# A change to a kernel

A Trainium2 kernel in raw Bass. Each change is traced through the code before it is run; then its result is given, and at the end why.

## The inputs

From the reference program:

~~~python
D_MODEL = 1024
BATCH = 1
SEQ = 1024
DEPTH = 1
PLE_DIM = 256
EPS = 1e-6
RG_WIDTH = 512
RG_BLOCKS = 8
RG_BLOCK_DIM = RG_WIDTH // RG_BLOCKS
RG_CONV = 4
RG_C = 8.0
FOX_HEADS = 8
FOX_HEAD_DIM = 64
FOX_WIDTH = FOX_HEADS * FOX_HEAD_DIM
FOX_QBLOCK = 128
FOX_F_BIAS = 3.0
ML_HEADS = 4
ML_HEAD_DIM = 128
ML_WIDTH = ML_HEADS * ML_HEAD_DIM
ML_CHUNK = 128
ML_F_BIAS = 3.0
MIX_WIDTH = RG_WIDTH + FOX_WIDTH + ML_WIDTH
IN_SIZES = (RG_WIDTH, RG_WIDTH,
            FOX_WIDTH, FOX_WIDTH, FOX_WIDTH, FOX_HEADS, FOX_WIDTH,
            ML_WIDTH, ML_WIDTH, ML_WIDTH, ML_HEADS, ML_HEADS, ML_WIDTH, ML_WIDTH)
IN_WIDTH = sum(IN_SIZES)
kernel_name = "hybrid_rglru_fox_mlstm_parallel_heads"
_drawn_inputs = setup_inputs
def setup_inputs(seed: int = 0) -> dict:
    key = jax.random.key(seed)
    ks = jax.random.split(key, 20)
    def nrm(k, shape, scale):
        return scale * jax.random.normal(k, shape, jnp.float32)
    u = jax.random.uniform(ks[10], (DEPTH, RG_WIDTH), jnp.float32, minval=0.9, maxval=0.999)
    a0 = u ** (1.0 / RG_C)
    rg_lambda = jnp.log(a0) - jnp.log1p(-a0)
    return {
        "x": nrm(ks[0], (BATCH, SEQ, D_MODEL), 1.0),
        "p": nrm(ks[1], (DEPTH, BATCH, SEQ, PLE_DIM), 1.0),
        "norm_g": 1.0 + nrm(ks[2], (DEPTH, D_MODEL), 0.02),
        "w_in": nrm(ks[3], (DEPTH, D_MODEL, IN_WIDTH), D_MODEL ** -0.5),
        "rg_conv_w": nrm(ks[4], (DEPTH, RG_CONV, RG_WIDTH), RG_CONV ** -0.5),
        "rg_conv_b": nrm(ks[5], (DEPTH, RG_WIDTH), 0.01),
        "rg_wa": nrm(ks[6], (DEPTH, RG_BLOCKS, RG_BLOCK_DIM, RG_BLOCK_DIM), RG_BLOCK_DIM ** -0.5),
        "rg_ba": nrm(ks[7], (DEPTH, RG_WIDTH), 0.01),
        "rg_wx": nrm(ks[8], (DEPTH, RG_BLOCKS, RG_BLOCK_DIM, RG_BLOCK_DIM), RG_BLOCK_DIM ** -0.5),
        "rg_bx": nrm(ks[9], (DEPTH, RG_WIDTH), 0.01),
        "rg_lambda": rg_lambda,
        "fox_b_f": FOX_F_BIAS + nrm(ks[11], (DEPTH, FOX_HEADS), 0.5),
        "fox_q_g": 1.0 + nrm(ks[12], (DEPTH, FOX_HEAD_DIM), 0.02),
        "fox_k_g": 1.0 + nrm(ks[13], (DEPTH, FOX_HEAD_DIM), 0.02),
        "ml_b_i": nrm(ks[14], (DEPTH, ML_HEADS), 0.5),
        "ml_b_f": ML_F_BIAS + nrm(ks[15], (DEPTH, ML_HEADS), 0.5),
        "w_out": nrm(ks[16], (DEPTH, MIX_WIDTH, D_MODEL), (MIX_WIDTH ** -0.5) * ((2 * DEPTH) ** -0.5)),
        "ple_norm_g": 1.0 + nrm(ks[17], (DEPTH, D_MODEL), 0.02),
        "w_ple_gate": nrm(ks[18], (DEPTH, D_MODEL, D_MODEL), D_MODEL ** -0.5),
        "w_ple": nrm(ks[19], (DEPTH, PLE_DIM, D_MODEL), 0.5 * PLE_DIM ** -0.5),
    }
def setup_inputs(seed=0):
    import zlib
    import numpy as np
    out = dict(_drawn_inputs(seed))
    spreads = {}
    factors = {'rg_conv_b': 4.632,
     'rg_ba': 64.0,
     'rg_bx': 64.0,
     'fox_b_f': 25.064,
     'fox_q_g': 8.0,
     'fox_k_g': 8.0,
     'ml_b_f': 21.477,
     'ple_norm_g': 64.0}
    for name, (base, spread) in spreads.items():
        noise = np.random.default_rng([zlib.crc32(name.encode()), seed]).standard_normal(out[name].shape)
        drawn = base * np.exp(spread * noise) if base else spread * noise
        out[name] = __import__('jax').numpy.asarray(drawn.astype(out[name].dtype))
    for name, factor in factors.items():
        out[name] = (out[name] * factor).astype(out[name].dtype)
    return out
~~~

## The kernel

This version passes the check below. Parts that the changes do not touch are left out, as marked.

~~~python
from contextlib import ExitStack
import concourse.bass as bass
from concourse import mybir
ALU = mybir.AluOpType
ACT = mybir.ActivationFunctionType
AX_X = mybir.AxisListType.X
F32 = mybir.dt.float32
FR = mybir.dt.float32r
P = 128
S = 1024
D = 1024
KD = D // P
HALF = 512
SB = S // P
PLE = 256
KP = PLE // P
EPS = 1e-6
KB = 1024
RG_W, FOX_W, ML_W = 512, 512, 512
FOX_H, FOX_D = 8, 64
ML_H = 4
CH = 128
NC = S // CH
CV = 130
RG_C = 8.0
NEG = -3.0e38
C_RX, C_RG = 0, 512
C_FQ, C_FK, C_FV, C_FF, C_FG = 1024, 1536, 2048, 2560, 2568
C_MQ, C_MK, C_MV, C_MI, C_MF, C_MO, C_MG = 3080, 3592, 4104, 4616, 4620, 4624, 5136
UNIT = {
    None: [],
    "F": [(C_FQ, 0), (C_FK, 1), (C_FV, 0), (C_FG, 1)],
    "M": [(C_MQ, 0), (C_MK, 1), (C_MV, 2), (C_MO, 0), (C_MG, 1)],
    "R": [(C_RX, 0), (C_RG, 1)],
}
TURNS = 4
FIRST = {None: 0, "F": 1, "M": 1 + 4 * 4, "R": 1 + 4 * 4 + 4 * 5}
BEFORE = {"F": 0, "M": 4, "R": 8}
FOX_ROW = RG_W // P
def spread(total, weights):
    return [total * sum(weights[:n + 1]) // sum(weights) for n in range(len(weights))]
FOX_WEIGHTS = [1, 1, 1, 1, 3, 3, 3, 3] * 2
FOX_EARLY = [1, 1, 2, 2]
FOX_LEAD = 32
PARAMS = 13
FA, FD = 13, 8
MA, MD = 16, 21
RA, RD = 9, 11
def ngroups(t):
    return sum(i % SB // 4 + 1 for i in range(t))
def uses(kind, turn, b):
    slot = UNIT[kind][b][1]
    n = 0
    for k in "FMR":
        mine = sum(1 for _, s in UNIT[k] if s == slot)
        if k == kind:
            return n + mine * turn + sum(1 for _, s in UNIT[k][:b + 1] if s == slot)
        n += mine * TURNS
def hybrid(nc, x, p, norm_g, w_in, conv_w, conv_b, wa, ba, wx, bx, lam, fox_b_f, q_g, k_g, ml_b_i, ml_b_f,
           w_out, ple_g, w_gate, w_ple, out):
    ctx = ExitStack()
    with ctx:
        BASE = 16512
        top = nc.sbuf_usable_end
        arena = ctx.enter_context(nc.sbuf_tensor("arena", [P, (top - BASE - 96) // 4], F32))
        def at(name, shape, dt, off):
            size = 4
            for n in shape[1:]:
                size *= n
            assert BASE + off + size <= top, (name, off, size)
            return nc.alloc_sbuf_tensor_at(name, shape, dt, offset=BASE + off)
        def sem(name):
            return ctx.enter_context(nc.semaphore(name))
# ... lines 74 to 79 left out
        Y = 100 * KB
        yt = at("yt", [P, 12, S], F32, Y)
        Y1, Y2, Y0 = Y, Y + 16 * KB, Y + 32 * KB
        C = Y + 48 * KB
# ... lines 84 to 88 left out
        prm = at("prm", [P, 96], F32, C + 2560)
# ... lines 90 to 92 left out
        SC = C + 4096
        zst = [at(f"zst{i}", [P, S], F32, SC + 4 * KB * i) for i in range(5)]
# ... lines 95 to 112 left out
        qb = [at(f"qb{i}", [P, S], FR, Y0 + (8 + 4 * i) * KB) for i in range(2)]
# ... lines 114 to 121 left out
        SM = S1 + 32 * KB
# ... lines 123 to 140 left out
        xc, tr, ti, tt, l1, l2, tg = [at(n, [P, S], F32, S1 + 4 * KB * i) for i, n in
                                      enumerate(("xc", "tr", "ti", "tt", "l1", "l2", "tg"))]
        wad = at("wad", [P, 2, P], F32, S1 + 28 * KB)
        rcol = at("rcol", [P, 8], F32, S1 + 35 * KB + 256)
# ... lines 145 to 159 left out
        ps = [ctx.enter_context(nc.psum_tensor(f"ps{i}", [P, 2 * HALF], F32)) for i in range(4)]
        pz = [ps[0][:, 0:HALF], ps[0][:, HALF:]]
        p_s = [ps[1], ps[2]]
        p_t, p_o = ps[3][:, 0:HALF], ps[3][:, HALF:]
        c_dram = nc.dram_tensor("c_scratch", [FOX_H, 2, S], F32).ap()
        g_dram = nc.dram_tensor("g_scratch", [ML_H, S], F32).ap()
        wl_dram = nc.dram_tensor("wl_scratch", [ML_H, NC], F32).ap()
# ... lines 167 to 177 left out
        s_z, s_ze = sem("z_half_done"), sem("z_half_saved")
        s_ga, s_gd, s_gm = sem("gate_act"), sem("gate_dve"), sem("gate_memsets")
# ... lines 180 to 185 left out
        s_on, s_ck = sem("fox_ones_ready"), sem("fox_c_loaded")
# ... lines 187 to 192 left out
        s_unit = sem("unit_finished")
# ... lines 194 to 200 left out
        s_ra, s_rd, s_rg, s_rw = sem("rg_act"), sem("rg_dve"), sem("rg_gates"), sem("rg_weights_loaded")
# ... lines 202 to 212 left out
        def blocks(kind, turn):
            n = len(UNIT[kind])
            return [(FIRST[kind] + n * turn + b, slot, c0 + P * turn) for b, (c0, slot) in enumerate(UNIT[kind])]
# ... lines 216 to 223 left out
                def col(c, n, src):
                    sp.dma_start(prm[:, c:c + n], src.rearrange("l (k p) -> (l p) k", p=P)).then_inc(s_par, 16)
# ... lines 226 to 241 left out
            def load_blocks(kind, turn):
                for b, (B, slot, col) in enumerate(blocks(kind, turn)):
                    if not (isinstance(B, int) and B < 3):
                        sp.wait_ge(s_ws, B - 2)
                    sp.dma_start(wraw[slot][:, :, :], w_cols[:, :, bass.ds(col, P)]).then_inc(s_wd[slot], 16)
# ... lines 247 to 250 left out
            def load_rows(src, n):
                for b in range(2):
                    if not isinstance(n, int) or n:
                        sp.wait_ge(s_ow, 2 * n + b - 1)
                    sp.dma_start(raw[b][:, :], src(b)).then_inc(s_od[b], 16)
# ... lines 256 to 304 left out
            def clear_rows():
                g.wait_ge(s_xT, 16)
                g.memset(rw[:, :], 0.0).then_inc(s_gm, 1)
                for h in range(2):
                    g.memset(qb[h][:, :].bitcast(F32), 0.0).then_inc(s_gm, 1)
                    g.memset(kb[h][:, :].bitcast(F32), 0.0).then_inc(s_gm, 1)
            def split(kind, turn):
                for b, (B, slot, _) in enumerate(blocks(kind, turn)):
                    g.wait_ge(s_wd[slot], 16 * uses(kind, turn, b))
                    if not (isinstance(B, int) and B < 3):
                        g.wait_ge(s_z, 2 * (B - 1))
                    g.tensor_tensor(tick[:, 2:3], tick[:, 0:1], tick[:, 1:2], ALU.add)
                    g.tensor_copy(wh[slot][:, :, :], wraw[slot][:, :, :]).then_inc(s_wh, 1)
                    g.wait_ge(s_wh, B)
                    g.tensor_tensor(wl[slot][:, :, :], wraw[slot][:, :, :], wh[slot][:, :, :],
                                    ALU.subtract).then_inc(s_ws, 1)
                    if isinstance(B, int) and B == 2:
                        clear_rows()
# ... lines 323 to 327 left out
        def _(pe):
            mm = nc.tensor.matmul
            def z_steps(kind, turn):
                for b, (B, slot, _) in enumerate(blocks(kind, turn)):
                    for half in range(2):
                        if half == 0:
                            pe.wait_ge(s_ws, B)
                        pe.wait_ge(s_ze, 2 * B + half - 1)
                        for k in range(KD):
                            cs = slice(half * HALF, (half + 1) * HALF)
                            mm(pz[half], wh[slot][:, k, :], uh[:, k, cs], start=(k == 0), stop=False)
                            mm(pz[half], wh[slot][:, k, :], ul[:, k, cs], start=False, stop=False)
                            last = mm(pz[half], wl[slot][:, k, :], uh[:, k, cs], start=False, stop=(k == KD - 1))
                            if k == KD - 1:
                                last.then_inc(s_z, 1)
                            yield
            def run(steps, n):
                for _ in range(n):
                    if next(steps, 0) == 0:
                        break
# ... lines 348 to 452 left out
            def mlstm(m, kind, turn):
# ... lines 454 to 457 left out
                run(steps, 4)
                pe.wait_ge(s_unit, 4 + m + 1)
                pe.wait_ge(s_md, MD * m + 1)
                for half in range(2):
# ... lines 462 to 484 left out
                for c in range(NC):
# ... lines 486 to 493 left out
                    if c < NC - 1:
                        o = p_s[1][:, (c % 2) * HALF:][:, 0:CV]
                        mm(o, kwh[:, c, :], vh2[:, c, :], start=True, stop=False)
                        mm(o, kwh[:, c, :], vl2[:, c, :], start=False, stop=False)
                        mm(o, kwl[:, c, :], vh2[:, c, :], start=False, stop=True).then_inc(s_mu, 1)
                    if c == 0:
                        pe.wait_ge(s_md, MD * m + 15)
# ... lines 501 to 504 left out
                    mm(o, sch[:, cs], vl2[:, c, :], start=False, stop=False)
                    mm(o, scl[:, cs], vh2[:, c, :], start=False, stop=True).then_inc(s_mx2, 1)
                    run(steps, todo // 2)
                    if c:
                        pe.wait_ge(s_mcl, (NC - 1) * m + c)
                        if c > 1:
                            pe.wait_ge(s_mt, NC * m + c - 1)
                    o = (p_t, p_o)[c % 2][:, 0:CV]
                    mm(o, qth[:, cs], chi[c % 2][:, :], start=True, stop=False)
                    mm(o, qth[:, cs], clo[c % 2][:, :], start=False, stop=False)
                    mm(o, qtl[:, cs], chi[c % 2][:, :], start=False, stop=True).then_inc(s_mi, 1)
                    run(steps, todo - todo // 2)
                pe.wait_ge(s_md, MD * m + 21)
                for i in range(NC):
                    last = nc.tensor.transpose(p_s[0][:, i * P:(i + 1) * P], hn[:, i, 0:P], ident[:, :])
                last.then_inc(s_mht, 1)
                run(steps, 100)
            def rglru(r, kind, turn):
                steps = z_steps(kind, turn)
                run(steps, 12)
                pe.wait_ge(s_unit, 8 + r + 1)
                pe.wait_ge(s_rw, 64 * (r + 1))
                pe.wait_ge(s_rd, RD * r + 4)
                for gate in range(2):
                    for half in range(2):
                        cs = slice(half * HALF, (half + 1) * HALF)
                        last = mm(p_s[gate][:, cs], wad[:, gate, :], xc[:, cs], start=True, stop=True)
                    last.then_inc(s_rg, 1)
                run(steps, 100)
            with pe.Fori(0, TURNS - 1) as a:
                fox(a, "F", a + 1)
            fox(TURNS - 1, "M", 0)
            with pe.Fori(0, TURNS - 1) as a:
                mlstm(a, "M", a + 1)
            mlstm(TURNS - 1, "R", 0)
            with pe.Fori(0, TURNS - 1) as a:
                rglru(a, "R", a + 1)
            rglru(TURNS - 1, None, 0)
            def row_block(grp, n, b):
                first, final = isinstance(n, int) and n == 0, isinstance(n, int) and n == 11
                if grp == 0:
                    pe.wait_ge(s_ow, n + 1)
                pe.wait_ge(s_yl, n + (12 * grp + 1))
                for i in range(4):
                    if first and grp == 0:
                        if i == 0:
                            pe.wait_ge(s_ze, 90)
                        if i == 1:
                            pe.wait_ge(s_ra, RA * (TURNS - 1) + 4)
                    if first and grp == 1:
                        pe.wait_ge(s_h, i + 1)
                    sl = slice(i * P, (i + 1) * P)
                    for dh in range(2):
                        cs = slice(dh * HALF, (dh + 1) * HALF)
                        o = ps[i][:, cs]
                        w_hi, w_lo = [wo[:, bass.ds(n, 1), j, cs].rearrange("p o d -> p (o d)") for j in range(2)]
                        mm(o, ysh[b][:, sl], w_hi, start=first, stop=False)
                        mm(o, ysh[b][:, sl], w_lo, start=False, stop=False)
                        last = mm(o, ysl[b][:, sl], w_hi, start=False, stop=final)
                    if final and i < 3:
                        last.then_inc(s_ob, 1)
                last.then_inc(s_om, 1)
            for grp in range(2):
                row_block(grp, 0, 0)
                row_block(grp, 1, 1)
                with pe.Fori(1, 5) as n:
                    row_block(grp, 2 * n, 0)
# ... lines 572 to 574 left out
            def h_transposes(i):
                if i == 0:
                    pe.wait_ge(s_h, 6)
                    pe.wait_ge(s_pp, 16)
                else:
                    pe.wait_ge(s_ql, i)
                for k in range(KD):
                    nc.tensor.transpose(ps[1][:, k * P:(k + 1) * P], ht[:, i, k * P:(k + 1) * P], ident[:, :])
                for k in range(KP):
                    last = nc.tensor.transpose(ps[0][:, k * P:(k + 1) * P], praw[:, i, k * P:(k + 1) * P], ident[:, :])
                last.then_inc(s_qt, 1)
# ... lines 586 to 607 left out
        def _(act):
# ... lines 609 to 612 left out
            for i in range(SB):
# ... lines 614 to 618 left out
                act.wait_ge(s_ssq, i + 1)
                af(r, r, ACT.Ln, bias=prm[:, 52:53], scale=1.0 / D).then_inc(s_ln, 1)
                act.wait_ge(s_ln, i + 1)
                af(r, r, ACT.Exp, scale=-0.5).then_inc(s_rstd, 1)
                if i == 4:
                    act.wait_ge(s_ng, 16)
# ... lines 625 to 633 left out
            af(maskr[:, :], maskf[:, :], ACT.Copy).then_inc(s_cc, 1)
            af(prm[:, 76:80], prm[:, 44:48], ACT.Abs).then_inc(s_lam0, 1)
            act.wait_ge(s_lam0, 1)
            af(prm[:, 56:60], prm[:, 76:80], ACT.Exp, scale=-1.0).then_inc(s_lam, 1)
            act.wait_ge(s_pc, 3)
            af(prm[:, 64:68], prm[:, 60:64], ACT.Ln).then_inc(s_lam, 1)
            act.wait_ge(s_gb, 48)
            act.wait_ge(s_xT, 16)
            for half in range(2):
                cs = slice(half * HALF, (half + 1) * HALF)
                act.wait_ge(s_z, half + 1)
                af(xb[0:96, cs], pz[half][0:96], ACT.Identity, bias=gcol[:, 0:1]).then_inc(s_ga, 1)
                af(ar[64:68, cs], pz[half][32:36], ACT.Copy).then_inc(s_ze, 1)
            act.wait_ge(s_ga, 2)
            af(ex[0:96, :], xb[0:96, :], ACT.Abs).then_inc(s_ga, 1)
            act.wait_ge(s_ga, 3)
            af(ex[0:96, :], ex[0:96, :], ACT.Exp, scale=-1.0).then_inc(s_ga, 1)
            act.wait_ge(s_ga, 4)
            af(ex[0:96, :], ex[0:96, :], ACT.Ln, bias=prm[0:96, 53:54]).then_inc(s_ga, 1)
            def save(kind, turn, upto, state, frees=None):
                while state[0] < upto // 8:
                    n = state[0]
                    b, half = n // 2, n % 2
                    B = FIRST[kind] + len(UNIT[kind]) * turn + b
                    act.wait_ge(s_z, 2 * B + half + 1)
                    if half == 0 and frees:
                        act.wait_ge(*frees[b])
                    af(zst[b][:, half * HALF:(half + 1) * HALF], pz[half], ACT.Copy).then_inc(s_ze, 1)
                    state[0] += 1
            st = [0]
            save("F", 0, 32, st)
            act.wait_ge(s_gm, 1)
            act.wait_ge(s_gd, 3)
            af(rw[0:4, :], ar[64:68, :], ACT.Copy).then_inc(s_ga, 1)
# ... lines 668 to 689 left out
            def fox(a, kind, turn):
# ... lines 691 to 700 left out
                for n in range(2):
                    act.wait_ge(s_ze, 2 * (FIRST["F"] + 4 * a + n) + 2)
                    af(pr[n][:, :], zst[n][:, :], ACT.Square).then_inc(s_fa, 1)
                act.wait_ge(s_ze, 2 * (FIRST["F"] + 4 * a + 3) + 2)
                af(og[:, :], zst[3][:, :], ACT.Tanh, scale=0.5).then_inc(s_fa, 1)
                for half in range(2):
                    act.wait_ge(s_vt, 2 * a + half + 1)
# ... lines 708 to 711 left out
                for n in range(2):
                    act.wait_ge(s_ms, 2 * a + n + 1)
                    af(rq[n][:, :], p_s[n][:, :], ACT.Ln, bias=prm[:, 52:53]).then_inc(s_fa, 1)
                for n in range(2):
                    act.wait_ge(s_fa, FA * a + 4 + n)
                    af(rq[n][:, :], rq[n][:, :], ACT.Exp, scale=-0.5).then_inc(s_fa, 1)
                act.wait_ge(s_fd, FD * a + 1)
                save(kind, turn, min(8, total), state, frees)
# ... lines 720 to 730 left out
                def probs(t):
                    h, i = t // SB, t % SB
                    n = (i + 1) * P
                    act.wait_ge(s_nm, 16 * a + t + 1)
                    if t >= 2:
                        act.wait_ge(s_pt, 24 * a + ngroups(t - 1))
                    af(pr[t % 2][:, 0:n], p_s[t % 2][:, 0:n], ACT.Exp, bias=sm[:, t % 2:t % 2 + 1],
                       accum_out=sm[:, 2 + t % 2:3 + t % 2]).then_inc(s_ex, 1)
                probs(0)
                for t in range(16):
# ... lines 741 to 754 left out
                    hi, lo = (slice(0, 64), slice(64, 128)) if h == 0 else (slice(64, 128), slice(0, 64))
                    af(oc[hi, :], p_o[lo, 0:2 * P], ACT.Copy).then_inc(s_oc, 1)
                    save(kind, turn, done + upto[t], state, frees)
            def mlstm(m, kind, turn):
# ... lines 759 to 764 left out
                B0 = FIRST["M"] + 5 * m
                act.wait_ge(s_unit, 4 + m + 1)
                act.dma_start(eg[:, :, :].rearrange("p c t -> p (c t)"),
                              g_dram[bass.ds(m, 1), :].broadcast_to([P, S])).then_inc(s_mg, 16)
                act.dma_start(dec[:, :], wl_dram[bass.ds(m, 1), :].broadcast_to([P, NC])).then_inc(s_mg, 16)
                act.wait_ge(s_ze, 2 * B0 + 2)
                af(qth[:, :], zst[0][:, :], ACT.Copy).then_inc(s_ma, 1)
                act.wait_ge(s_md, MD * m + 1)
                af(kth[:, :], zst[1][:, :], ACT.Copy).then_inc(s_ma, 1)
                for half in range(2):
                    act.wait_ge(s_mvt, 2 * m + half + 1)
# ... lines 776 to 780 left out
                for c in range(NC):
                    af(eg[:, c, :], eg[:, c, :], ACT.Exp, bias=ucol[:, c, 0:1], scale=-1.0).then_inc(s_ma, 1)
                save(kind, turn, min(16, total), state, frees)
                act.wait_ge(s_md, MD * m + 10)
                af(kwh[:, :, :].rearrange("p c d -> p (c d)"), zst[1][:, :], ACT.Copy).then_inc(s_ma, 1)
                act.wait_ge(s_md, MD * m + 14)
                af(sch[:, :], eg[:, :, :].rearrange("p c t -> p (c t)"), ACT.Copy).then_inc(s_ma, 1)
                act.wait_ge(s_ze, 2 * (B0 + 4) + 2)
                af(zst[3][:, :], zst[3][:, :], ACT.Tanh, scale=0.5).then_inc(s_ma, 1)
                af(yt[:, bass.ds(4 + m, 1), :].rearrange("p o s -> p (o s)"), zst[4][:, :], ACT.Tanh, scale=0.5)\
                    .then_inc(s_ma, 1)
# ... lines 792 to 794 left out
                        act.wait_ge(s_mc, (NC - 1) * m + c + 1)
                        if c > 0:
                            act.wait_ge(s_mi, NC * m + c)
                        af(chi[(c + 1) % 2][:, :], cf[:, :], ACT.Copy).then_inc(s_mch, 1)
                    act.wait_ge(s_mi, NC * m + c + 1)
                    if c > 1:
                        act.wait_ge(s_mh, NC * m + c - 1)
                    af(ti2[c % 2][:, :], (p_t, p_o)[c % 2][:, 0:CV], ACT.Identity, scale=ucol[:, c, 2:3])\
                        .then_inc(s_mt, 1)
                    save(kind, turn, done + upto[c], state, frees)
                save(kind, turn, total, state, frees)
            def loads(n, b):
                return 8 * (n - b) + 16
            def rows(grp, n, b, weights=None):
                first = isinstance(n, int) and n == 0
                if grp == 0:
                    if first:
                        act.wait_ge(s_z, 90)
                        act.wait_ge(s_rd, RD * (TURNS - 1) + 4)
                    act.wait_ge(s_od[b], loads(n, b))
                    af(wo[:, bass.ds(n, 1), 0, :].rearrange("p o d -> p (o d)"), raw[b][:, :], ACT.Copy)\
                        .then_inc(s_oh, 1)
                if isinstance(n, int) and n == 11:
                    act.wait_ge(s_unit, 13)
                if not (isinstance(n, int) and n < 2) or grp:
                    act.wait_ge(s_om, n + (12 * grp - 1))
                af(ysh[b][:, :], yt[:, bass.ds(n, 1), grp * HALF:(grp + 1) * HALF].rearrange("p o s -> p (o s)"),
                   ACT.Copy).then_inc(s_yh, 1)
                if weights:
                    act.wait_ge(s_od[b], loads(n + 10, b))
                    to = wo[:, bass.ds(n - 2, 1), 0, :].rearrange("p o d -> p (o d)")
                    if weights == "gate":
                        act.wait_ge(s_pg, n - 1)
                        af(to, raw[b][:, :], ACT.Identity, scale=pcol[:, b:b + 1]).then_inc(s_oh, 1)
                    else:
                        af(to, raw[b][:, :], ACT.Copy).then_inc(s_oh, 1)
            def rglru(r, kind, turn):
                state = [0]
                total = 16 * len(UNIT[kind])
                B0 = FIRST["R"] + 2 * r
                frees = [(s_rd, RD * r + 4), (s_rd, RD * r + 5)]
                act.wait_ge(s_unit, 8 + r + 1)
                act.wait_ge(s_rz, 1)
                for gate, w in enumerate((wa, wx)):
                    for b in range(2):
                        act.dma_start(wad[64 * b:64 * b + 64, gate, 64 * b:64 * b + 64],
                                      w[0, bass.ds(2 * r + b, 1), :, :].rearrange("o c d -> (o c) d")).then_inc(s_rw, 16)
                act.wait_ge(s_ze, 2 * B0 + 4)
                act.wait_ge(s_rd, RD * r + 1)
                af(xc[:, :], zst[0][:, :], ACT.Identity, bias=rcol[:, 4:5], scale=rcol[:, 3:4]).then_inc(s_ra, 1)
                af(tg[:, :], zst[1][:, :], ACT.Tanh, scale=0.5).then_inc(s_ra, 1)
                if kind is None:
                    rows(0, 0, 0)
                save(kind, turn, min(8, total), state, frees)
                for gate, o in enumerate((tr, ti)):
                    act.wait_ge(s_rg, 2 * r + gate + 1)
                    af(o[:, :], p_s[gate][:, :], ACT.Tanh, bias=rcol[:, 5 + gate:6 + gate], scale=0.5)\
                        .then_inc(s_ra, 1)
                if kind is None:
                    rows(0, 1, 1)
                act.wait_ge(s_rd, RD * r + 6)
                af(tt[:, :], tr[:, :], ACT.Tanh).then_inc(s_ra, 1)
                act.wait_ge(s_ra, RA * r + 5)
                af(tr[:, :], tr[:, :], ACT.Exp, scale=-1.0).then_inc(s_ra, 1)
                save(kind, turn, min(16, total), state, frees)
                nc.scalar.preload_act_table_set("natural_log_exp_and_others")
                act.wait_ge(s_rd, RD * r + 7)
                af(l1[:, :], tt[:, :], ACT.Ln, scale=2.0).then_inc(s_ra, 1)
                af(l2[:, :], tt[:, :], ACT.Ln, bias=prm[:, 53:54]).then_inc(s_ra, 1)
                if kind is None:
                    rows(0, 2, 0)
                save(kind, turn, min(24, total), state, frees)
                act.wait_ge(s_rd, RD * r + 8)
                af(l1[:, :], l1[:, :], ACT.Exp, scale=0.5).then_inc(s_ra, 1)
                save(kind, turn, total, state, frees)
            with act.Fori(0, TURNS - 1) as a:
                fox(a, "F", a + 1)
            fox(TURNS - 1, "M", 0)
            with act.Fori(0, TURNS - 1) as a:
                mlstm(a, "M", a + 1)
            mlstm(TURNS - 1, "R", 0)
            with act.Fori(0, TURNS - 1) as a:
                rglru(a, "R", a + 1)
            rglru(TURNS - 1, None, 0)
            rows(0, 3, 1)
            with act.Fori(2, 5) as n:
                rows(0, 2 * n, 0)
                rows(0, 2 * n + 1, 1)
            rows(0, 10, 0)
            rows(0, 11, 1)
            rows(1, 0, 0)
            rows(1, 1, 1)
# ... lines 887 to 890 left out
            rows(1, 11, 1, "ple")
            def halves(i, b):
                act.wait_ge(s_qt, i + 1)
                if isinstance(i, int) and i == 0:
                    act.wait_ge(s_yl, 24)
                    act.wait_ge(s_yh, 24)
                if not (isinstance(i, int) and i < 2):
                    act.wait_ge(s_gt2, 2 * (i - 1))
                af(hth[b][:, :, :].rearrange("p k s -> p (k s)"), ps[1][:, :], ACT.Copy)
                af(pth[b][:, :, :].rearrange("p k s -> p (k s)"), ps[0][:, 0:KP * P], ACT.Copy).then_inc(s_qh, 1)
            def stats(i, b):
                c = hr[:, b:b + 1]
                if not (isinstance(i, int) and i < 2):
                    act.wait_ge(s_th, i - 1)
                if not (isinstance(i, int) and i == 0):
                    act.wait_ge(s_q1, i)
                af(junk2[:, :], ht[:, bass.ds(i, 1), :].rearrange("p o d -> p (o d)"), ACT.Square, accum_out=c)\
                    .then_inc(s_q1, 1)
                act.wait_ge(s_q1, i + 1)
                af(c, c, ACT.Ln, bias=hr[:, 2:3], scale=4.0 / D).then_inc(s_q2, 1)
                act.wait_ge(s_q2, i + 1)
                af(c, c, ACT.Exp, scale=-0.5).then_inc(s_q3, 1)
            def gate(i, b):
                act.wait_ge(s_gt2, 2 * i + 1)
                act.wait_ge(s_q3, i + 1)
                if not (isinstance(i, int) and i < 2):
                    act.wait_ge(s_fin, i - 1)
                af(th[b][:, :], ps[2][:, :], ACT.Tanh, scale=hr[:, b:b + 1]).then_inc(s_th, 1)
            halves(0, 0)
            act.wait_ge(s_hr, 1)
# ... lines 921 to 931 left out
        def _(dve):
# ... lines 933 to 938 left out
            for i in range(SB):
                dve.wait_ge(s_rstd, i + 1)
                v.tensor_scalar(xt[:, i, :], xt[:, i, :], prm[:, 80 + i:81 + i], None, ALU.mult).then_inc(s_xn, 1)
                if i == 4:
                    dve.wait_ge(s_ng, 16)
# ... lines 944 to 950 left out
            dve.wait_ge(s_par, PARAMS * 16)
            v.tensor_scalar(prm[:, 54:55], prm[:, 48:49], FOX_D ** -0.5, None, ALU.mult).then_inc(s_pc, 1)
            dve.wait_ge(s_ssq, 2)
            v.memset(rm[0:96, :], 1.0).then_inc(s_gv, 1)
# ... lines 955 to 959 left out
            def small(ins):
                pc[0] += 1
                ins.then_inc(s_pc, 1)
                dve.wait_ge(s_pc, 1 + pc[0])
# ... lines 964 to 1005 left out
            def fox(a):
# ... lines 1007 to 1032 left out
                def maxima(t):
                    n = (t % SB + 1) * P
                    dve.wait_ge(s_sc, 16 * a + t + 1)
                    v.tensor_reduce(sm[:, 4 + t % 2:5 + t % 2], p_s[t % 2][:, 0:n], AX_X, ALU.max).then_inc(s_mx, 1)
                    dve.wait_ge(s_mx, 16 * a + t + 1)
                    v.tensor_scalar(sm[:, t % 2:t % 2 + 1], sm[:, 4 + t % 2:5 + t % 2], -1.0, None, ALU.mult)\
                        .then_inc(s_nm, 1)
                def scale(t):
                    n = (t % SB + 1) * P
                    dve.wait_ge(s_ex, 16 * a + t + 1)
                    v.reciprocal(sm[:, 6 + t % 2:7 + t % 2], sm[:, 2 + t % 2:3 + t % 2]).then_inc(s_rc, 1)
                    dve.wait_ge(s_rc, 16 * a + t + 1)
                    v.tensor_scalar(pr[t % 2][:, 0:n], pr[t % 2][:, 0:n], sm[:, 6 + t % 2:7 + t % 2], None, ALU.mult)\
                        .then_inc(s_pn, 1)
# ... lines 1047 to 1049 left out
                for t in range(16):
                    h, i = t // SB, t % SB
                    for g in range(i // 4 + 1):
# ... lines 1053 to 1055 left out
                        v.tensor_tensor(pt[:, j0:j1, P:], p_t[:, 0:(j1 - j0) * P].rearrange("p (j q) -> p j q", q=P),
                                        pt[:, j0:j1, 0:P], ALU.subtract).then_inc(s_pl, 1)
                        if g == 0 and i >= 4 and t + 2 < 16:
                            maxima(t + 2)
# ... lines 1060 to 1064 left out
                    dve.wait_ge(s_oc, 16 * a + t + 1)
                    v.tensor_tensor(oc[hi, :], p_o[hi, 0:2 * P], oc[hi, :], ALU.add).then_inc(s_oa, 1)
                    dve.wait_ge(s_oa, 16 * a + t + 1)
                    v.tensor_tensor(ot[hi, i * P:(i + 1) * P], oc[hi, 0:P], oc[hi, P:], ALU.add).then_inc(s_ot, 1)
                dve.wait_ge(s_ot, 16 * a + 16)
                dve.wait_ge(s_og, a + 1)
                v.scalar_tensor_tensor(yt[:, bass.ds(a, 1), :].rearrange("p o s -> p (o s)"), ot[:, :], 0.5,
                                       og[:, :], ALU.mult, ALU.mult).then_inc(s_unit, 1)
            def mlstm(m):
                B0 = FIRST["M"] + 5 * m
                yrow = yt[:, bass.ds(4 + m, 1), :].rearrange("p o s -> p (o s)")
                e2 = eg[:, :, :].rearrange("p c t -> p (c t)")
                dve.wait_ge(s_unit, 4 + m + 1)
                dve.wait_ge(s_ze, 2 * (B0 + 1) + 2)
                v.tensor_scalar(zst[1][:, :], zst[1][:, :], CH ** -0.5, None, ALU.mult).then_inc(s_md, 1)
                v.tensor_copy(ucol[:, :, :], cols[:, :, :, bass.ds(m, 1)].rearrange("p c q o -> p c (q o)"))\
                    .then_inc(s_md, 1)
# ... lines 1082 to 1084 left out
                dve.wait_ge(s_ma, MA * m + 1)
                v.tensor_tensor(qtl[:, :], zst[0][:, :], qth[:, :], ALU.subtract).then_inc(s_md, 1)
                dve.wait_ge(s_ma, MA * m + 2)
                v.tensor_tensor(ktl[:, :], zst[1][:, :], kth[:, :], ALU.subtract).then_inc(s_md, 1)
                for half in range(2):
                    dve.wait_ge(s_ma, MA * m + 3 + half)
                    v.tensor_tensor(vl2[:, 4 * half:4 * half + 4, 0:P], (p_t, p_o)[half].rearrange(
                        "p (c e) -> p c e", e=P), vh2[:, 4 * half:4 * half + 4, 0:P], ALU.subtract).then_inc(s_md, 1)
                dve.wait_ge(s_mkt, m + 1)
                dve.wait_ge(s_md, MD * m + 7)
# ... lines 1095 to 1097 left out
                v.tensor_tensor(kwl[:, :, :].rearrange("p c d -> p (c d)"), zst[1][:, :],
                                kwh[:, :, :].rearrange("p c d -> p (c d)"), ALU.subtract).then_inc(s_md, 1)
                v.scalar_tensor_tensor(eg[:, :, :], eg[:, :, :], 1.0, tri[:, :].unsqueeze(1).broadcast_to([P, NC, CH]),
                                       ALU.min, ALU.mult).then_inc(s_md, 1)
                dve.wait_ge(s_md, MD * m + 12)
                for half in range(2):
                    cs = slice(half * HALF, (half + 1) * HALF)
                    dve.wait_ge(s_mst, 2 * m + half + 1)
                    v.tensor_tensor(e2[:, cs], e2[:, cs], p_s[0][:, cs], ALU.mult).then_inc(s_md, 1)
                dve.wait_ge(s_ma, MA * m + 14)
                v.tensor_tensor(scl[:, :], e2, sch[:, :], ALU.subtract).then_inc(s_md, 1)
                dve.wait_ge(s_ma, MA * m + 16)
                v.scalar_tensor_tensor(zst[4][:, :], yrow, 1.0, zst[4][:, :], ALU.add, ALU.mult).then_inc(s_md, 1)
                dve.wait_ge(s_md, MD * m + 16)
                v.scalar_tensor_tensor(yrow, zst[3][:, :], 1.0, zst[4][:, :], ALU.add, ALU.mult).then_inc(s_md, 1)
                for c in range(NC):
                    if c < NC - 1:
# ... lines 1115 to 1117 left out
                        v.scalar_tensor_tensor(cf[:, :], cf[:, :], dec[:, c:c + 1], p_s[1][:, (c % 2) * HALF:][:, 0:CV],
                                               ALU.mult, ALU.add).then_inc(s_mc, 1)
                        dve.wait_ge(s_mch, (NC - 1) * m + c + 1)
                        v.tensor_tensor(clo[(c + 1) % 2][:, :], cf[:, :], chi[(c + 1) % 2][:, :], ALU.subtract)\
# ... lines 1122 to 1129 left out
                dve.wait_ge(s_md, MD * m + 18)
                v.tensor_tensor(den[:, :], den[:, :], ucol[:, :, 1], ALU.max).then_inc(s_md, 1)
                dve.wait_ge(s_md, MD * m + 19)
                v.reciprocal(den[:, :], den[:, :]).then_inc(s_md, 1)
                dve.wait_ge(s_md, MD * m + 20)
                v.tensor_tensor(hn[:, :, 0:P], hn[:, :, 0:P], bc(den[:, :], P), ALU.mult).then_inc(s_md, 1)
                dve.wait_ge(s_mht, m + 1)
                v.scalar_tensor_tensor(yrow, p_s[0][:, :], 0.25, yrow, ALU.mult, ALU.mult).then_inc(s_unit, 1)
            def rows(grp, n, b, weights=None):
                if grp == 0:
                    dve.wait_ge(s_oh, n + 1)
                    w = wo[:, bass.ds(n, 1), :, :].rearrange("p o j d -> p (o j) d")
                    v.tensor_tensor(w[:, 1, :], raw[b][:, :], w[:, 0, :], ALU.subtract).then_inc(s_ow, 1)
                dve.wait_ge(s_yh, n + (12 * grp + 1))
                v.tensor_tensor(ysl[b][:, :], yt[:, bass.ds(n, 1), grp * HALF:(grp + 1) * HALF]
                                .rearrange("p o s -> p (o s)"), ysh[b][:, :], ALU.subtract).then_inc(s_yl, 1)
                if weights:
                    dve.wait_ge(s_oh, n + 11)
                    w = wo[:, bass.ds(n - 2, 1), :, :].rearrange("p o j d -> p (o j) d")
                    if weights == "gate":
                        dve.wait_ge(s_pg, n - 1)
                        v.scalar_tensor_tensor(w[:, 1, :], raw[b][:, :], pcol[:, b:b + 1], w[:, 0, :], ALU.mult,
                                               ALU.subtract).then_inc(s_ow, 1)
                    else:
                        v.tensor_tensor(w[:, 1, :], raw[b][:, :], w[:, 0, :], ALU.subtract).then_inc(s_ow, 1)
            def ple_column(n, b):
                if not (isinstance(n, int) and n < 4):
                    dve.wait_ge(s_ow, n + 9)
                v.tensor_copy(pcol[:, b:b + 1], prm[:, 8:16][:, bass.ds(n - 2, 1)]).then_inc(s_pg, 1)
            def rglru(r, last=False):
                stt = v.scalar_tensor_tensor
                dve.wait_ge(s_unit, 8 + r + 1)
                v.tensor_copy(rcol[:, :], prm[:, 16:48].rearrange("p (q k) -> p q k", k=4)[:, :, bass.ds(r, 1)]
                              .rearrange("p q o -> p (q o)")).then_inc(s_rd, 1)
                dve.wait_ge(s_ra, RA * r + 1)
                for j in range(1, 4):
                    if j > 1:
                        dve.wait_ge(s_rd, RD * r + j)
                    stt(xc[:, j:], zst[0][:, 0:S - j], rcol[:, 3 - j:4 - j], xc[:, j:], ALU.mult, ALU.add)\
                        .then_inc(s_rd, 1)
                if last:
                    rows(0, 0, 0)
                dve.wait_ge(s_ra, RA * r + 2)
                stt(tg[:, :], tg[:, :], 1.0, zst[1][:, :], ALU.add, ALU.mult).then_inc(s_rd, 1)
                dve.wait_ge(s_ra, RA * r + 3)
                v.tensor_scalar(tr[:, :], tr[:, :], 1.0, rcol[:, 7:8], ALU.add, ALU.mult).then_inc(s_rd, 1)
                if last:
                    rows(0, 1, 1)
                dve.wait_ge(s_ra, RA * r + 6)
                v.tensor_scalar(tt[:, :], tt[:, :], 1e-18, None, ALU.max).then_inc(s_rd, 1)
                dve.wait_ge(s_ra, RA * r + 8)
                v.tensor_tensor(l1[:, :], l1[:, :], l2[:, :], ALU.subtract).then_inc(s_rd, 1)
                stt(xc[:, :], ti[:, :], 1.0, xc[:, :], ALU.add, ALU.mult).then_inc(s_rd, 1)
                if last:
                    rows(0, 2, 0)
                dve.wait_ge(s_rd, RD * r + 9)
                dve.wait_ge(s_ra, RA * r + 9)
                stt(xc[:, :], xc[:, :], 0.5, l1[:, :], ALU.mult, ALU.mult).then_inc(s_rd, 1)
                dve.wait_ge(s_rd, RD * r + 10)
                v.tensor_tensor_scan(ti[:, :], tr[:, :], xc[:, :], 0.0, ALU.mult, ALU.add).then_inc(s_rd, 1)
                dve.wait_ge(s_rd, RD * r + 11)
                stt(yt[:, bass.ds(8 + r, 1), :].rearrange("p o s -> p (o s)"), ti[:, :], 0.5, tg[:, :], ALU.mult,
                    ALU.mult).then_inc(s_unit, 1)
            dve.wait_ge(s_gm, 5)
            v.memset(qb[0][64:66, :].bitcast(F32), 1.0).then_inc(s_on, 1)
            v.memset(qb[1][0:2, :].bitcast(F32), 1.0).then_inc(s_on, 1)
            with dve.Fori(0, TURNS - 1) as a:
                fox(a)
            fox(TURNS - 1)
            dve.wait_ge(s_unit, 5)
            v.memset(vh2[:, :, P:P + 1].bitcast(F32), 1.0).then_inc(s_mone, 1)
            v.memset(vh2[:, :, P + 1:CV].bitcast(F32), 0.0).then_inc(s_mone, 1)
            v.memset(vl2[:, :, P:CV].bitcast(F32), 0.0).then_inc(s_mone, 1)
            with dve.Fori(0, TURNS - 1) as a:
                mlstm(a)
            mlstm(TURNS - 1)
            dve.wait_ge(s_unit, 9)
            v.memset(wad[:, :, :], 0.0).then_inc(s_rz, 1)
            with dve.Fori(0, TURNS - 1) as a:
                rglru(a)
            rglru(TURNS - 1, last=True)
            def save_h(i):
                dve.wait_ge(s_hx, 16 * SB)
                if i % 4 < 3:
                    dve.wait_ge(s_ob, 3 * (i // 4) + i % 4 + 1)
                else:
                    dve.wait_ge(s_om, 12 * (i // 4 + 1))
                v.tensor_tensor(ht[:, i, :], ht[:, i, :], ps[i % 4][:, :], ALU.add).then_inc(s_h, 1)
            rows(0, 3, 1)
            with dve.Fori(2, 5) as n:
# ... lines 1220 to 1240 left out
            def lows(i, b):
                dve.wait_ge(s_qh, i + 1)
                if not (isinstance(i, int) and i < 2):
                    dve.wait_ge(s_gt2, 2 * (i - 1))
                v.tensor_tensor(htl[b][:, :, :].rearrange("p k s -> p (k s)"), ps[1][:, :],
                                hth[b][:, :, :].rearrange("p k s -> p (k s)"), ALU.subtract)
                v.tensor_tensor(ptl[b][:, :, :].rearrange("p k s -> p (k s)"), ps[0][:, 0:KP * P],
                                pth[b][:, :, :].rearrange("p k s -> p (k s)"), ALU.subtract).then_inc(s_ql, 1)
            def final(i, b):
                h = ht[:, bass.ds(i, 1), :].rearrange("p o d -> p (o d)")
                dve.wait_ge(s_th, i + 1)
                dve.wait_ge(s_gt2, 2 * i + 2)
                v.scalar_tensor_tensor(th[b][:, :], th[b][:, :], 1.0, ps[3][:, :], ALU.add, ALU.mult).then_inc(s_t1, 1)
                dve.wait_ge(s_t1, i + 1)
                v.scalar_tensor_tensor(h, th[b][:, :], 0.5, h, ALU.mult, ALU.add).then_inc(s_fin, 1)
            lows(0, 0)
            lows(1, 1)
# ... lines 1258 to 1263 left out
def bc(ap, n):
    return ap.unsqueeze(2).broadcast_to([ap.shape[0], ap.shape[1], n])
_INS = ["x", "p", "norm_g", "w_in", "rg_conv_w", "rg_conv_b", "rg_wa", "rg_ba", "rg_wx", "rg_bx", "rg_lambda",
        "fox_b_f", "fox_q_g", "fox_k_g", "ml_b_i", "ml_b_f", "w_out", "ple_norm_g", "w_ple_gate", "w_ple"]
def kernel(**inputs):
# ... lines 1269 to 1273 left out
    for name in _INS:
        a = _np.ascontiguousarray(inputs[name])
        arrays[f"in_{name}"] = a
        args.append(nc.dram_tensor(f"in_{name}", a.shape, mybir.dt.from_np(a.dtype), kind="ExternalInput").ap())
    args.append(nc.dram_tensor("out_0", (1, S, D), F32, kind="ExternalOutput").ap())
# ... lines 1279 to 1282 left out
~~~

## The check

Each version is built for the chip and then run in the instruction-level simulator with its race detector on. The run must end, and the outputs must be finite and agree with the reference within bounds. A version can fail by a data race, a semaphore race, a deadlock, NaN or inf, wrong values, a read of memory that it has not written, or a refusal by the build. The simulator fills memory that was never written with NaN and refuses most reads of bytes that still belong to an earlier tile. The race detector takes semaphore waits and drains, with what follows from them, as order. Queue order serves between TensorE's matmuls and transposes, except in the row-tile case below; on another engine it does not order a compute instruction's write after an earlier compute instruction's read, whatever the distance. It also counts as data races, when nothing orders them, two engines on one PSUM bank and 32-partition quadrant, reads included; two matmuls from different row tiles of one tiling mode into one bank and quadrant; and two Pool instructions in which different Q7 cores both read or both write the same 16 partitions, the cores being counted from each operand's start partition. A wait on an engine's compute instruction covers its earlier compute instructions. Most reads of SBUF or PSUM bytes last written under another tensor's name are refused, padding included.

## Change 1, to the kernel above

~~~diff
--- before.py
+++ after.py
@@ -45,7 +45,7 @@
 PARAMS = 13
 FA, FD = 13, 8
 MA, MD = 16, 21
-RA, RD = 9, 11
+RA, RD = 17, 20
 def ngroups(t):
     return sum(i % SB // 4 + 1 for i in range(t))
 def uses(kind, turn, b):
@@ -521,15 +521,15 @@
                 run(steps, 100)
             def rglru(r, kind, turn):
                 steps = z_steps(kind, turn)
-                run(steps, 12)
+                run(steps, 8)
                 pe.wait_ge(s_unit, 8 + r + 1)
                 pe.wait_ge(s_rw, 64 * (r + 1))
-                pe.wait_ge(s_rd, RD * r + 4)
-                for gate in range(2):
-                    for half in range(2):
-                        cs = slice(half * HALF, (half + 1) * HALF)
-                        last = mm(p_s[gate][:, cs], wad[:, gate, :], xc[:, cs], start=True, stop=True)
-                    last.then_inc(s_rg, 1)
+                for half in range(2):
+                    cs = slice(half * HALF, (half + 1) * HALF)
+                    pe.wait_ge(s_rd, RD * r + 4 + 3 * half)
+                    for gate in range(2):
+                        mm(p_s[gate][:, cs], wad[:, gate, :], xc[:, cs], start=True, stop=True).then_inc(s_rg, 1)
+                    run(steps, 3)
                 run(steps, 100)
             with pe.Fori(0, TURNS - 1) as a:
                 fox(a, "F", a + 1)
@@ -550,7 +550,7 @@
                         if i == 0:
                             pe.wait_ge(s_ze, 90)
                         if i == 1:
-                            pe.wait_ge(s_ra, RA * (TURNS - 1) + 4)
+                            pe.wait_ge(s_ra, RA * (TURNS - 1) + 7)
                     if first and grp == 1:
                         pe.wait_ge(s_h, i + 1)
                     sl = slice(i * P, (i + 1) * P)
@@ -810,7 +810,8 @@
                 if grp == 0:
                     if first:
                         act.wait_ge(s_z, 90)
-                        act.wait_ge(s_rd, RD * (TURNS - 1) + 4)
+                    if isinstance(n, int) and n == 1:
+                        act.wait_ge(s_rd, RD * (TURNS - 1) + 7)
                     act.wait_ge(s_od[b], loads(n, b))
                     af(wo[:, bass.ds(n, 1), 0, :].rearrange("p o d -> p (o d)"), raw[b][:, :], ACT.Copy)\
                         .then_inc(s_oh, 1)
@@ -832,40 +833,48 @@
                 state = [0]
                 total = 16 * len(UNIT[kind])
                 B0 = FIRST["R"] + 2 * r
-                frees = [(s_rd, RD * r + 4), (s_rd, RD * r + 5)]
+                frees = [(s_rd, RD * r + 7), (s_rd, RD * r + 8)]
+                halves = [slice(0, HALF), slice(HALF, S)]
                 act.wait_ge(s_unit, 8 + r + 1)
                 act.wait_ge(s_rz, 1)
                 for gate, w in enumerate((wa, wx)):
                     for b in range(2):
                         act.dma_start(wad[64 * b:64 * b + 64, gate, 64 * b:64 * b + 64],
                                       w[0, bass.ds(2 * r + b, 1), :, :].rearrange("o c d -> (o c) d")).then_inc(s_rw, 16)
-                act.wait_ge(s_ze, 2 * B0 + 4)
                 act.wait_ge(s_rd, RD * r + 1)
-                af(xc[:, :], zst[0][:, :], ACT.Identity, bias=rcol[:, 4:5], scale=rcol[:, 3:4]).then_inc(s_ra, 1)
-                af(tg[:, :], zst[1][:, :], ACT.Tanh, scale=0.5).then_inc(s_ra, 1)
+                for half, cs in enumerate(halves):
+                    act.wait_ge(s_ze, 2 * B0 + half + 1)
+                    af(xc[:, cs], zst[0][:, cs], ACT.Identity, bias=rcol[:, 4:5], scale=rcol[:, 3:4]).then_inc(s_ra, 1)
                 if kind is None:
                     rows(0, 0, 0)
+                act.wait_ge(s_ze, 2 * B0 + 4)
+                af(tg[:, :], zst[1][:, :], ACT.Tanh, scale=0.5).then_inc(s_ra, 1)
                 save(kind, turn, min(8, total), state, frees)
-                for gate, o in enumerate((tr, ti)):
-                    act.wait_ge(s_rg, 2 * r + gate + 1)
-                    af(o[:, :], p_s[gate][:, :], ACT.Tanh, bias=rcol[:, 5 + gate:6 + gate], scale=0.5)\
-                        .then_inc(s_ra, 1)
+                for half, cs in enumerate(halves):
+                    for gate, o in enumerate((tr, ti)):
+                        act.wait_ge(s_rg, 4 * r + 2 * half + gate + 1)
+                        af(o[:, cs], p_s[gate][:, cs], ACT.Tanh, bias=rcol[:, 5 + gate:6 + gate], scale=0.5)\
+                            .then_inc(s_ra, 1)
                 if kind is None:
                     rows(0, 1, 1)
-                act.wait_ge(s_rd, RD * r + 6)
-                af(tt[:, :], tr[:, :], ACT.Tanh).then_inc(s_ra, 1)
-                act.wait_ge(s_ra, RA * r + 5)
-                af(tr[:, :], tr[:, :], ACT.Exp, scale=-1.0).then_inc(s_ra, 1)
+                for half, cs in enumerate(halves):
+                    act.wait_ge(s_rd, RD * r + 9 + 2 * half)
+                    af(tt[:, cs], tr[:, cs], ACT.Tanh).then_inc(s_ra, 1)
                 save(kind, turn, min(16, total), state, frees)
+                for half, cs in enumerate(halves):
+                    act.wait_ge(s_ra, RA * r + 8 + half)
+                    af(tr[:, cs], tr[:, cs], ACT.Exp, scale=-1.0).then_inc(s_ra, 1)
                 nc.scalar.preload_act_table_set("natural_log_exp_and_others")
-                act.wait_ge(s_rd, RD * r + 7)
-                af(l1[:, :], tt[:, :], ACT.Ln, scale=2.0).then_inc(s_ra, 1)
-                af(l2[:, :], tt[:, :], ACT.Ln, bias=prm[:, 53:54]).then_inc(s_ra, 1)
+                for half, cs in enumerate(halves):
+                    act.wait_ge(s_rd, RD * r + 13 + half)
+                    af(l1[:, cs], tt[:, cs], ACT.Ln, scale=2.0).then_inc(s_ra, 1)
+                    af(l2[:, cs], tt[:, cs], ACT.Ln, bias=prm[:, 53:54]).then_inc(s_ra, 1)
+                save(kind, turn, min(24, total), state, frees)
                 if kind is None:
                     rows(0, 2, 0)
-                save(kind, turn, min(24, total), state, frees)
-                act.wait_ge(s_rd, RD * r + 8)
-                af(l1[:, :], l1[:, :], ACT.Exp, scale=0.5).then_inc(s_ra, 1)
+                for half, cs in enumerate(halves):
+                    act.wait_ge(s_rd, RD * r + 15 + half)
+                    af(l1[:, cs], l1[:, cs], ACT.Exp, scale=0.5).then_inc(s_ra, 1)
                 save(kind, turn, total, state, frees)
             with act.Fori(0, TURNS - 1) as a:
                 fox(a, "F", a + 1)
@@ -1161,38 +1170,44 @@
                 dve.wait_ge(s_unit, 8 + r + 1)
                 v.tensor_copy(rcol[:, :], prm[:, 16:48].rearrange("p (q k) -> p q k", k=4)[:, :, bass.ds(r, 1)]
                               .rearrange("p q o -> p (q o)")).then_inc(s_rd, 1)
-                dve.wait_ge(s_ra, RA * r + 1)
-                for j in range(1, 4):
-                    if j > 1:
-                        dve.wait_ge(s_rd, RD * r + j)
-                    stt(xc[:, j:], zst[0][:, 0:S - j], rcol[:, 3 - j:4 - j], xc[:, j:], ALU.mult, ALU.add)\
-                        .then_inc(s_rd, 1)
+                halves = [slice(0, HALF), slice(HALF, S)]
+                for half in range(2):
+                    dve.wait_ge(s_ra, RA * r + 1 + half)
+                    for j in range(1, 4):
+                        if j > 1:
+                            dve.wait_ge(s_rd, RD * r + 3 * half + j)
+                        lo, hi = (j, HALF) if half == 0 else (HALF, S)
+                        stt(xc[:, lo:hi], zst[0][:, lo - j:hi - j], rcol[:, 3 - j:4 - j], xc[:, lo:hi], ALU.mult,
+                            ALU.add).then_inc(s_rd, 1)
                 if last:
                     rows(0, 0, 0)
-                dve.wait_ge(s_ra, RA * r + 2)
+                dve.wait_ge(s_ra, RA * r + 3)
                 stt(tg[:, :], tg[:, :], 1.0, zst[1][:, :], ALU.add, ALU.mult).then_inc(s_rd, 1)
-                dve.wait_ge(s_ra, RA * r + 3)
-                v.tensor_scalar(tr[:, :], tr[:, :], 1.0, rcol[:, 7:8], ALU.add, ALU.mult).then_inc(s_rd, 1)
+                for half, cs in enumerate(halves):
+                    dve.wait_ge(s_ra, RA * r + 4 + 2 * half)
+                    v.tensor_scalar(tr[:, cs], tr[:, cs], 1.0, rcol[:, 7:8], ALU.add, ALU.mult).then_inc(s_rd, 1)
+                    dve.wait_ge(s_ra, RA * r + 5 + 2 * half)
+                    stt(xc[:, cs], ti[:, cs], 1.0, xc[:, cs], ALU.add, ALU.mult).then_inc(s_rd, 1)
                 if last:
                     rows(0, 1, 1)
-                dve.wait_ge(s_ra, RA * r + 6)
-                v.tensor_scalar(tt[:, :], tt[:, :], 1e-18, None, ALU.max).then_inc(s_rd, 1)
-                dve.wait_ge(s_ra, RA * r + 8)
-                v.tensor_tensor(l1[:, :], l1[:, :], l2[:, :], ALU.subtract).then_inc(s_rd, 1)
-                stt(xc[:, :], ti[:, :], 1.0, xc[:, :], ALU.add, ALU.mult).then_inc(s_rd, 1)
+                for half, cs in enumerate(halves):
+                    dve.wait_ge(s_ra, RA * r + 8 + half)
+                    v.tensor_scalar(tt[:, cs], tt[:, cs], 1e-18, None, ALU.max).then_inc(s_rd, 1)
+                for half, cs in enumerate(halves):
+                    dve.wait_ge(s_ra, RA * r + 13 + 2 * half)
+                    v.tensor_tensor(l1[:, cs], l1[:, cs], l2[:, cs], ALU.subtract).then_inc(s_rd, 1)
                 if last:
                     rows(0, 2, 0)
-                dve.wait_ge(s_rd, RD * r + 9)
-                dve.wait_ge(s_ra, RA * r + 9)
-                stt(xc[:, :], xc[:, :], 0.5, l1[:, :], ALU.mult, ALU.mult).then_inc(s_rd, 1)
-                dve.wait_ge(s_rd, RD * r + 10)
-                v.tensor_tensor_scan(ti[:, :], tr[:, :], xc[:, :], 0.0, ALU.mult, ALU.add).then_inc(s_rd, 1)
-                dve.wait_ge(s_rd, RD * r + 11)
-                stt(yt[:, bass.ds(8 + r, 1), :].rearrange("p o s -> p (o s)"), ti[:, :], 0.5, tg[:, :], ALU.mult,
-                    ALU.mult).then_inc(s_unit, 1)
-            dve.wait_ge(s_gm, 5)
-            v.memset(qb[0][64:66, :].bitcast(F32), 1.0).then_inc(s_on, 1)
-            v.memset(qb[1][0:2, :].bitcast(F32), 1.0).then_inc(s_on, 1)
+                for half, cs in enumerate(halves):
+                    dve.wait_ge(s_ra, RA * r + 16 + half)
+                    stt(xc[:, cs], xc[:, cs], 0.5, l1[:, cs], ALU.mult, ALU.mult).then_inc(s_rd, 1)
+                    dve.wait_ge(s_rd, RD * r + 17 + 2 * half)
+                    before = ti[:, HALF - 1:HALF] if half else 0.0
+                    v.tensor_tensor_scan(ti[:, cs], tr[:, cs], xc[:, cs], before, ALU.mult, ALU.add).then_inc(s_rd, 1)
+                    dve.wait_ge(s_rd, RD * r + 18 + 2 * half)
+                    y = stt(yt[:, bass.ds(8 + r, 1), cs].rearrange("p o s -> p (o s)"), ti[:, cs], 0.5, tg[:, cs],
+                            ALU.mult, ALU.mult)
+                y.then_inc(s_unit, 1)
             with dve.Fori(0, TURNS - 1) as a:
                 fox(a)
             fox(TURNS - 1)
~~~

### Trace

1. The hunks, in the diff's order.
 - `RA, RD = 17, 20`: per-turn counts of `s_ra` and `s_rd`.
 - PE `rglru`: 8 early z steps; gate matmuls by half into `p_s[gate][:, cs]`, four `s_rg` increments a turn, and `run(steps, 3)` between.
 - PE `row_block`: the i == 1 wait becomes `RA * (TURNS - 1) + 7`.
 - ACT `rows`: the `s_rd` wait moves from n == 0 (+4) to n == 1 (+7).
 - ACT `rglru`: `frees` becomes 7 and 8; xc, tr, ti, tt, l1, l2 are done by half; tg is moved behind `rows(0, 0, 0)`.
 - DVE `rglru`: convolution, gates, subtract, product, scan and output are done by half.
 - Same hunk, its end: `dve.wait_ge(s_gm, 5)` and the two memsets of `qb[0][64:66]` and `qb[1][0:2]` to 1.0, each with `.then_inc(s_on, 1)`, are deleted.

2. `RD` count on DVE. rcol copy 1; convolution half 0: 2, 3, 4; half 1: 5, 6, 7; tg 8; tr half 0 9, xc half 0 10; tr half 1 11, xc half 1 12; tt 13, 14; l1 subtract 15, 16; product 17, scan 18, product 19, scan 20. Total 20, as the constant says.

3. `RA` count on ACT. xc 1, 2; tg 3; tr/ti half 0 4, 5; half 1 6, 7; tt 8, 9; Exp of tr 10, 11; Ln pairs 12, 13 and 14, 15; Exp of l1 16, 17. Total 17. Turn 0 starts at 0, turn 1 at 17, turn 3 at 51 on `s_ra` and 60 on `s_rd`.

4. Does the halved convolution read what is not yet there? Half 0 writes `xc[:, j:512]` and reads `zst[0][:, 0:512-j]`. DVE waits for `s_ra` 1, which follows `s_ze >= 2 * B0 + 1`. Half 1 reads `zst[0][:, 512-j:1024-j]` after `s_ra` 2, which follows `s_ze >= 2 * B0 + 2`. Between taps the waits are `3 * half + j`: 2, 3 in half 0 and 5, 6 in half 1, exactly the previous taps. The first tap of half 1 is disjoint from half 0 of xc. Closed.

5. Are the gate matmuls ordered? PE waits for `s_rd` 4 and then 7, when each half is complete. `s_rg` goes half 0 gate 0, half 0 gate 1, half 1 gate 0, half 1 gate 1: 1 to 4, and ACT waits `4 * r + 2 * half + gate + 1`: 1, 2, 3, 4, the same order. Half 0 and half 1 of `p_s[gate]` are 512 fp32 each, 2 KiB, so separate banks: PE may write one while ACT reads the other. In turn 3 the range is 13 to 16. Closed by these counts.

6. Does DVE overwrite xc while PE reads it? `stt(xc[:, cs], ti[:, cs], ...)` waits for `s_ra` 5 or 7; these come from ACT instructions issued after the waits on `s_rg` 2 or 4, so both matmuls on that half have finished. Closed.

7. In-place steps. ACT writes `tr` by Exp after `s_ra` 8 + half, the Tanh that reads it. DVE clamps tt half after the same value. Ln waits for `s_rd` 13 + half. The subtract waits for `s_ra` 13 and 15, the l2 of each half. Exp of l1 waits for 15 + half. The product waits for 16 + half, which follows `s_rd` 15 + half and so covers xc at 10 and 12. Each closes.

8. Does the scan carry its state? Half 1 takes `before = ti[:, HALF - 1:HALF]`, a [P, 1] fp32 operand in SBUF. DVE has waited for `s_rd` 18, scan 0, before that. The output of half 0 also reads only `ti[:, 0:512]`, while scan 1 writes 512 upward. The first output has no increment; the second raises `s_unit`, and a wait on an engine's compute instruction covers its earlier compute instructions. Closed.

9. The save into `zst[0]` and `zst[1]` for the next turn waits for `s_rd` 7 and 8: the last tap, and the tg product reading `zst[1]`. ACT's own xc read of `zst[0]` precedes 7, and its tg read precedes 8. Closed. With 8 early z steps PE needs one free bank each time; `pe.wait_ge(s_ze, 2 * B + half - 1)` holds the next half. The remainder runs in 3, 3 and the rest, and ACT's first save needs `s_z` after that first 8 steps only. No cycle appears.

10. The moved `s_rd` wait in `rows`: n == 0 now writes `wo` row 0 and `ysh[0]` before the convolution may be done. The addresses of `wo`, `ysh` and `raw` are left out, so an overlap with `zst[0]` or xc cannot be settled.

11. Who now raises `s_on`? It is `sem("fox_ones_ready")`. The only printed increments are the two removed memsets; no added line in the diff has one, and the left-out lines are unchanged. The passing code reached 2. The wait itself lies in a left-out part (fox or its neighbours) and cannot be quoted. But the semaphore exists to tell another engine that the ones rows are written. DVE's writes to `qb` rows need a cross-engine wait before TensorE reads them or a DMA follows, because the Trainium skill says engines synchronise only through semaphores. The diff removes no wait on `s_on`. A wait for 1 or 2 on it therefore never passes: `s_on` stays at 0.

12. What follows? Either the score matmuls of fox or a c-row load stand behind that wait. Then `s_sc` stays short, DVE's `maxima` waits for `s_sc >= 16 * a + t + 1` for ever, and `s_unit` stays at 1. All of this is in fox, turn 0, before any of the rewritten rglru code. Were there no waiter, `clear_rows` would leave rows 64:66 of `qb[0]` and 0:2 of `qb[1]` at 0.0, the forget-gate terms multiplied by them would vanish, and values would be wrong, not NaN.

13. Weighing. The halved rglru counts all close. The removal of the ones memsets does not: it takes the only printed increments of `s_on` with it, on every schedule, in the first fox turn. The forecast is a hang there; wrong values are the fallback if nobody waits, and step 10 is only a later possibility.

Verdict before the run: it deadlocks (chance of passing: 3 in 100).

### Result

The version deadlocked.

~~~text
DeadlockException: Deadlock detected!
simulate(): machine quiescent with 13 timeline(s) still parked — deadlock:
  The program has branches, so an instruction said to be still to come may never run.
  Core 0: PE is stuck at I-1247 (RegisterAlu, just before kernel.py:415): fox_ones_ready (Sem148) is 0 and must be >= 2. Nothing found on this core adds to it.
  Core 0: SP is stuck at I-7319 (FusedRegOps, just before kernel.py:246): w_split (Sem130) is 8 and must be >= 9. PL I-543 (TensorTensor, kernel.py:319) adds 1 on each pass of its loop, and PL is stuck in that loop at I-538; 17 more instructions would add to it.
  Core 0: ACT is stuck at I-4558 (
~~~

## Trying a fix

Step 11 found this fault. The message's fox_ones_ready is s_on: PE needs 2, the value is 0, and nothing adds to it, because the change deleted both memsets of qb with their increments. The w_split wait of SP is another parked timeline; the message is cut at ACT.

~~~diff
--- before.py
+++ after.py
@@ -1209,4 +1209,7 @@
                             ALU.mult, ALU.mult)
                 y.then_inc(s_unit, 1)
+            dve.wait_ge(s_gm, 5)
+            v.memset(qb[0][64:66, :].bitcast(F32), 1.0).then_inc(s_on, 1)
+            v.memset(qb[1][0:2, :].bitcast(F32), 1.0).then_inc(s_on, 1)
             with dve.Fori(0, TURNS - 1) as a:
                 fox(a)
~~~

The restored lines stand before the first fox turn, wait for the five Pool memsets, write both pairs of ones rows and bring s_on to 2, as in the passing version. The halved rglru stays and now runs for the first time. Its counts, 17 and 20 a turn, close on the printed lines. The risk left is step 10: row 0 of wo and ysh[0] are written without the old s_rd wait, at addresses left out. A pass is likely. Chance of passing: 88 in 100.

The patched version passed the check.

The pass confirms that the three restored lines bring `s_on` to 2 before `fox`, and that the halved `rglru` holds with them; the patched version was not run on a chip. The patch cures the fault and gives up nothing of the halving. The pass also removes, for the simulator, the forecast's doubt about row 0 of `wo` and `ysh[0]`. Each restored line was not tested alone.

## Why change 1 failed

The rule is that a wait for a count needs increments left in the program that reach it. The PE wait for 2 stayed while both increments went. The line of that wait is left out; the message gives its threshold and the value 0.

Before the change, `dve.wait_ge(s_gm, 5)` put the two memsets after the five of `clear_rows`, and their `.then_inc(s_on, 1)` released PE only once the rows held 1.0. A chip would hang as well: the Trainium skill's page "Debugging Trainium Hangs" lists an unsatisfiable semaphore wait as a usual cause.

The trace in hindsight. Steps 11 and 12 decided it. The PE wait was left out, so step 11 inferred it from the semaphore's purpose; the message settles which engine waits.

Step 8 is inexact: "also reads only `ti[:, 0:512]`". The first output also reads `tg[:, cs]`, written at `s_rd` 8 and covered by the wait for 18.

The recounts 17 and 20 hold. The patched version's pass shows that the simulator found no fault in the writes of step 10; it does not show the left-out addresses. Step 12's wrong-values fallback was not run.

To carry over. When a diff deletes lines, wherever they stand, check them for semaphore increments and initialising writes, and match every removed `then_inc` against the waits that stay.
